# A change to a kernel

A Trainium2 kernel in Tile for eight cores. Each change is traced through the code before it is run; then its result is given, and at the end why.

## The inputs

From the reference program:

~~~python
D_MODEL = 1024
BATCH = 1
SEQ = 1024
DEPTH = 1
CHUNK = 64
MIX_WIDTH = D_MODEL
ATTN_WIDTH = MIX_WIDTH // 2
N_HEADS = 8
HEAD_DIM = ATTN_WIDTH // N_HEADS
POOL_WIDTH = MIX_WIDTH - ATTN_WIDTH
POOL_WINDOWS = (2, 4, 8, 16)
N_POOL_GROUPS = len(POOL_WINDOWS)
POOL_GROUP = POOL_WIDTH // N_POOL_GROUPS
IN_WIDTH = 3 * ATTN_WIDTH + N_HEADS + POOL_WIDTH
D_FF = -(-(8 * D_MODEL) // (3 * 256)) * 256
Q_BLOCK = 128
EPS = 1e-6
kernel_name = "fox_pool_hybrid_block"
_drawn_inputs = setup_float32
def setup_float32(seed: int = 0) -> dict:
    key = jax.random.key(0)
    ks = jax.random.split(key, 13)
    f32 = jnp.float32
    nrm = lambda k, shape, scale: jax.random.normal(k, shape, f32) * scale
    return {
        "x": jax.random.normal(ks[0], (BATCH, SEQ, D_MODEL), f32),
        "norm1_g": 1.0 + nrm(ks[1], (DEPTH, D_MODEL), 0.05),
        "w_in": nrm(ks[2], (DEPTH, D_MODEL, IN_WIDTH), D_MODEL ** -0.5),
        "b_forget": 2.0 + nrm(ks[3], (DEPTH, N_HEADS), 0.5),
        "w_pool": nrm(ks[4], (DEPTH, N_POOL_GROUPS, POOL_GROUP, POOL_GROUP), POOL_GROUP ** -0.5),
        "pool_scale": 1.0 + nrm(ks[5], (DEPTH, POOL_WIDTH), 0.1),
        "w_out": nrm(ks[6], (DEPTH, MIX_WIDTH, D_MODEL), MIX_WIDTH ** -0.5),
        "norm2_g": 1.0 + nrm(ks[7], (DEPTH, D_MODEL), 0.05),
        "w_gate": nrm(ks[8], (DEPTH, D_MODEL, D_FF), D_MODEL ** -0.5),
        "w_up": nrm(ks[9], (DEPTH, D_MODEL, D_FF), D_MODEL ** -0.5),
        "w_down": nrm(ks[10], (DEPTH, D_FF, D_MODEL), D_FF ** -0.5),
        "final_g": 1.0 + nrm(ks[11], (D_MODEL,), 0.05),
    }
def setup_float32(seed=0):
    import zlib
    import numpy as np
    out = dict(_drawn_inputs(seed))
    spreads = {}
    factors = {}
    for name, (base, spread) in spreads.items():
        noise = np.random.default_rng([zlib.crc32(name.encode()), seed]).standard_normal(out[name].shape)
        drawn = base * np.exp(spread * noise) if base else spread * noise
        out[name] = __import__('jax').numpy.asarray(drawn.astype(out[name].dtype))
    for name, factor in factors.items():
        out[name] = (out[name] * factor).astype(out[name].dtype)
    return out
def setup_inputs():
    return {k: jnp.asarray(v).astype(jnp.bfloat16) for k, v in setup_float32(0).items()}
~~~

## The kernel

This version passes the check below.

~~~python
import random
import numpy as np
import ml_dtypes
import concourse.bass as bass
from concourse import mybir
from concourse.libnrt import PhysicalAddress, get_dma_mask_from_physical, logical_to_physical_core_id
from concourse.kernels.custom_comms.mesh import tile_mesh_alltoall_device
BF = mybir.dt.bfloat16
F32 = mybir.dt.float32
ALU = mybir.AluOpType
ACT = mybir.ActivationFunctionType
AX = mybir.AxisListType
ET = mybir.EngineType
G8 = [list(range(8))]
EPS = 1e-6
NEG = -1e30
HF = 1408
NF = 11
FG = [(0, 2), (2, 2), (4, 2), (6, 2), (8, 2), (10, 1)]
def input_shard_spec():
    return {}
def _consts():
    p = np.arange(128)
    ident = np.eye(128, dtype=np.float32)
    bands = np.zeros((4, 128, 272), np.float32)
    for g, w in enumerate((2, 4, 8, 16)):
        t, s = p[:, None], p[None, :]
        inside = (t <= s) & (t >= s - w + 1)
        bands[g, :, 0:128] = inside / w - ident
        bands[g, :, 128:256] = inside / np.minimum(s + 1, w) - ident
        s16 = np.arange(16)[None, :]
        bands[g, :, 256:272] = (t - 128 >= s16 - w + 1) / w
    return bands.astype(ml_dtypes.bfloat16)
class Plan:
    LAT = {"T": 0.2, "V": 0.13, "S": 0.16, "P": 0.2, "D": 0.0}
    def __init__(self, banks, alloc, filler):
        self.ops, self.banks, self.alloc, self.filler, self.tiles = [], banks, alloc, filler, {}
        self.rank = 0
    def add(self, eng, dur, fn, r=(), w=(), ps=(), t0=0.0, lat=0.0):
        self.ops.append((eng, dur, fn, tuple(r), tuple(w), tuple(ps), t0, self.rank, lat))
    def graph(self):
        ops, n = self.ops, len(self.ops)
        deps = [set() for _ in range(n)]
        last_w, readers, self.users = {}, {}, {}
        for i, (eng, dur, fn, r, w, ps, t0, rank, lat) in enumerate(ops):
            for k in ps:
                self.users.setdefault(k, []).append(i)
            for k in r:
                if k in last_w:
                    deps[i].add(last_w[k])
                readers.setdefault(k, []).append(i)
            for k in w:
                if k in last_w:
                    deps[i].add(last_w[k])
                deps[i].update(readers.get(k, ()))
                last_w[k] = i
                readers[k] = []
            deps[i].discard(i)
        self.succ = [[] for _ in range(n)]
        for i in range(n):
            for d in deps[i]:
                self.succ[d].append(i)
        self.deps = deps
        self.tail = [0.0] * n
        for i in reversed(range(n)):
            self.tail[i] = ops[i][1] + ops[i][8] + max([self.tail[j] + self.LAT[ops[i][0]] for j in self.succ[i]], default=0.0)
    def simulate(self, prio, bucket, pe_free):
        ops, n = self.ops, len(self.ops)
        end, free = [None] * n, {"T": pe_free}
        missing = [len(d) for d in self.deps]
        ready = {i: ops[i][6] for i in range(n) if not missing[i]}
        uses_left = {k: len(u) for k, u in self.users.items()}
        uses_end = dict.fromkeys(self.users, 0.0)
        bank_of, bank_tile, order = {}, [None] * self.banks, []
        while ready:
            best = None
            for i, t in ready.items():
                eng, ps = ops[i][0], ops[i][5]
                t = max(t, free.get(eng, 0.0))
                bank = None
                if ps and ps[0] not in bank_of:
                    for b, k in enumerate(bank_tile):
                        tb = 0.0 if k is None else (None if uses_left[k] else uses_end[k] + 0.2)
                        if tb is not None and (bank is None or tb < bank[0]):
                            bank = (tb, b)
                    if bank is None:
                        continue
                    t = max(t, bank[0])
                cand = (int(t / bucket), prio[i], i, t, bank)
                if best is None or cand < best:
                    best = cand
            if best is None:
                return None
            _, _, i, t, bank = best
            eng, dur, ps = ops[i][0], ops[i][1], ops[i][5]
            if bank is not None:
                bank_of[ps[0]] = bank[1]
                bank_tile[bank[1]] = ps[0]
            order.append((i, t))
            del ready[i]
            free[eng] = end[i] = t + dur
            for k in ps:
                uses_left[k] -= 1
                uses_end[k] = max(uses_end[k], end[i])
            for j in self.succ[i]:
                missing[j] -= 1
                if not missing[j]:
                    ready[j] = max([ops[j][6]] + [end[d] + ops[d][8] + (0.06 if ops[d][0] == ops[j][0] else self.LAT[ops[d][0]]) for d in self.deps[j]])
        return max(end), order, bank_of
    def emit(self, pe_free=0.0, tries=300):
        self.graph()
        n, rng, best = len(self.ops), random.Random(7), None
        for step in range(tries):
            a, b, noise = rng.choice((0.0, 0.5, 1.0, 2.0, 4.0)), rng.choice((0.1, 0.25, 0.5)), (rng.choice((0.3, 1.0, 3.0)) if step > 15 else 0.0)
            prio = [a * 4.0 * self.ops[i][7] - self.tail[i] + noise * rng.random() for i in range(n)]
            got = self.simulate(prio, b, pe_free)
            if got is not None and (best is None or got[0] < best[0]):
                best = got
        _, order, bank_of = best
        print("PLANBEST", best[0])
        pe = pe_free
        for i, t in order:
            eng, dur, fn, r, w, ps, t0, rank, lat = self.ops[i]
            for k in ps:
                if k not in self.tiles:
                    self.tiles[k] = self.alloc(k, bank_of[k])
            if eng == "T":
                self.filler(t - pe)
                pe = t + dur
            fn()
        return best[0]
def on_chip(arm):
    rank = arm.logical % 8
    phys = [logical_to_physical_core_id(arm.logical - rank + r, arm.node_id_4, trn_type="TRN2") for r in range(8)]
    return rank, phys
def send_to_root(tc, dst, src, more):
    with tc.collective(replica_groups=G8, shared_outs=[dst], sems=2 + more) as cc:
        passed = cc.remote_sem_update_broadcast(cc.sems[2]).ins if more else None
        for arm in tc.SwitchCoreId([ET.Pool], n=256):
            rank, phys = on_chip(arm)
            masks = [get_dma_mask_from_physical(p, phys[0]) for p in phys]
            pa = PhysicalAddress.from_phys(phys[0])
            cc.remote_dma(dst[:, rank, :], src, remote_sem=cc.sems[rank // 4], pid=pa.pnc, routing_id=pa.rid, dma_engine_mask=masks[rank])
            if rank == 0:
                for h in range(2):
                    cc.wait_inc(cc.sems[h], sum(bin(m).count("1") for m in masks[4 * h:4 * h + 4]), acquire=[dst[:, 4 * h:4 * h + 4, :]])
        if more:
            cc.wait_inc(cc.sems[2], passed.remote_sem_inc(), acquire=[dst])
def send_to_partner(tc, dst, src):
    with tc.collective(replica_groups=G8, shared_outs=[dst], sems=2) as cc:
        passed = cc.remote_sem_update_broadcast(cc.sems[1]).ins
        for arm in tc.SwitchCoreId([ET.Pool], n=256):
            rank, phys = on_chip(arm)
            mask = get_dma_mask_from_physical(phys[rank], phys[rank ^ 1])
            pa = PhysicalAddress.from_phys(phys[rank ^ 1])
            cc.remote_dma(dst, src, remote_sem=cc.sems[0], pid=pa.pnc, routing_id=pa.rid, dma_engine_mask=mask)
            cc.wait_inc(cc.sems[0], bin(mask).count("1"), acquire=[dst])
        cc.wait_inc(cc.sems[1], passed.remote_sem_inc(), acquire=[dst])
def kernel(tc, ins, outs):
    nc = tc.nc
    bands_d = nc.inline_tensor(_consts(), name="cst_bands")
    pid = nc.sync.partition_id()
    x, w_in, w_out = ins["x"], ins["w_in"], ins["w_out"]
    V, S, T, P = nc.vector, nc.scalar, nc.tensor, nc.gpsimd
    with (
        tc.sbuf_pool(name="sb", bufs=1) as sb,
        tc.sbuf_pool(name="wk", bufs=2) as wk,
        tc.manual_schedule(engines={ET.SP, ET.PE, ET.Activation, ET.DVE}),
        tc.psum_pool(name="one", bufs=1) as pso,
        tc.psum_pool(name="fill", bufs=1) as psf,
        nc.allow_non_contiguous_dma(reason="column slices of the weights"),
    ):
        tile = lambda name, shape, dt: sb.tile(shape, dt, name=name)
        cb = tile("cb", [128, 384], BF)
        cf = tile("cf", [128, 256], F32)
        band = tile("band", [128, 272], BF)
        vt = tile("vt", [8, 128], BF)
        bfor = tile("bfor", [128, 1], BF)
        psc = tile("psc", [128, 1], BF)
        fing = tile("fing", [128, 1024], BF)
        g2b = tile("g2b", [128, 1024], BF)
        xown = tile("xown", [128, 1024], BF)
        xres = [tile(f"xres{h}", [128, 1024], BF) for h in range(2)]
        wuv = tile("wuv", [128, 8, 193], BF)
        wqk = tile("wqk", [128, 8, 128], BF)
        wpl = tile("wpl", [128, 64], BF)
        wo = [tile(f"wo{c}", [128, 8, 512], BF) for c in range(2)]
        wgu = [tile(f"wgu{i}", [128, 2, 8, n * 128], BF) for i, (_, n) in enumerate(FG)]
        wd = [tile(f"wd{c}", [128, NF, 512], BF) for c in range(2)]
        ident, m_qk, m_kq = cb[:, 0:128], cb[:, 128:256], cb[:, 256:384]
        D = nc.sync.dma_start
        wi = w_in[0].rearrange("(k p) c -> p k c", p=128)
        D(out=xown[:], in_=x[0, bass.ds(pid * 128, 128), :])
        D(out=vt[:], in_=ins["norm1_g"].rearrange("o (k p) -> (o k) p", p=128))
        D(out=wuv[:, :, 128:192], in_=wi[:, :, bass.ds(pid * 64 + 1024, 64)])
        D(out=wuv[:, :, 0:128], in_=wi[:, :, bass.ds((pid // 2) * 128 + 1544, 128)])
        D(out=wuv[:, :, 192:193], in_=wi[:, :, bass.ds(pid + 1536, 1)])
        D(out=wqk[:, :, 0:64], in_=wi[:, :, bass.ds(pid * 64, 64)])
        D(out=wqk[:, :, 64:128], in_=wi[:, :, bass.ds(pid * 64 + 512, 64)])
        D(out=bfor[:], in_=ins["b_forget"][0:1, bass.ds(pid, 1)].to_broadcast([128, 1]))
        S.preload_act_table_set("natural_log_exp_and_others")
        zz = tile("zz", [128, 512], BF)
        g1c = tile("g1c", [128, 8], F32)
        zero4 = tile("zero4", [128, 4], F32)
        epsc = tile("epsc", [128, 1], F32)
        qm = tile("qm", [67, 1024], BF)
        km = tile("km", [67, 1024], BF)
        hl = tile("hl", [128, 8, 3], BF)
        uv = tile("uv", [128, 8, 193], BF)
        bfor32 = tile("bfor32", [128, 1], F32)
        psc32 = tile("psc32", [128, 1], F32)
        hT = sb.tile([128, 2, 8, 4, 128], BF, name="hT", tag="hT")
        hsrc = tile("hsrc", [128, 2, 4, 128], BF)
        xs = tile("xs", [128, 1024], BF)
        zf, lf, cum, cneg, negp, negq, az, ee, ll = [tile(n, [128, 8], F32) for n in "zf lf cum cneg negp negq az ee ll".split()]
        negm = tile("negm", [128, 8], BF)
        pt = tile("pt", [128, 8, 1024], BF)
        at = tile("at", [128, 8, 64], BF)
        pooled = tile("pooled", [128, 1024], BF)
        ms = [tile(f"ms{h}", [128, 4, 2, 128], BF) for h in range(2)]
        mr = [tile(f"mr{h}", [128, 8, 128], BF) for h in range(2)]
        st = tile("st", [128, 16], F32)
        y = [tile(f"y{h}", [128, 1024], F32) for h in range(2)]
        yg = [tile(f"yg{h}", [128, 1024], F32) for h in range(2)]
        yb = [tile(f"yb{h}", [128, 1024], BF) for h in range(2)]
        h2T = [tile(f"h2T{h}", [128, 8, 128], BF) for h in range(2)]
        aT = [tile(f"aT{h}", [128, NF, 128], BF) for h in range(2)]
        pb = [tile(f"pb{h}", [128, 1024], BF) for h in range(2)]
        rb = [tile(f"rb{h}", [128, 1024], BF) for h in range(2)]
        ob = [tile(f"ob{h}", [128, 1024], BF) for h in range(2)]
        og = []
        V.memset(zz[:], 0.0)
        V.memset(cb[:, 0:128], 1.0)
        V.memset(cb[:, 128:384], 0.0)
        V.memset(cf[:, 0:128], 1.0)
        V.memset(cf[:, 128:256], -1.0)
        P.memset(epsc[:], EPS)
        sel = lambda t, op, fill, sign: P.affine_select(out=t, in_=t, pattern=[[-sign, 128]], compare_op=op, fill=fill, base=0, channel_multiplier=sign)
        sel(cb[:, 0:128], ALU.is_equal, 0.0, 1)
        sel(cb[:, 128:256], ALU.is_ge, NEG, 1)
        sel(cb[:, 256:384], ALU.is_ge, NEG, -1)
        sel(cf[:, 0:128], ALU.is_gt, 0.0, 1)
        P.memset(uv[:, :, 192:193], 1.0)
        P.memset(hl[:, :, 0:1], 1.0)
        P.memset(zero4[:], 0.0)
        V.memset(qm[64:67, :], 1.0)
        V.memset(qm[64:65, :], 0.0)
        fill = psf.tile([128, 512], F32, name="fill")
        def fill_pe(n):
            for _ in range(n):
                T.matmul(fill[:], zz[:, 0:128], zz[:], start=True, stop=True)
        fill_pe(9)
        pl = Plan(7, lambda k, b: pso.tile([128, 512], F32, name=k, tag=f"bank{b}"), lambda gap: fill_pe(int(max(0.0, gap) * 0.6 / 0.3)))
        tl = pl.tiles
        def rsqrt(out, tmp, in_):
            S.activation(tmp, in_, ACT.Ln, bias=epsc[:in_.shape[0]])
            S.activation(out, tmp, ACT.Exp, scale=-0.5)
        def square_sum(dst, src):
            junk = sb.tile([128, 1024], BF, name="junk", tag="junk")
            S.activation(junk[:src.shape[0], :src.shape[1]], src, ACT.Square, scale=1.0 / 32.0, accum_out=dst)
        def norm_rows():
            square_sum(st[:, 0:1], xown[:])
            rsqrt(st[:, 1:2], st[:, 2:3], st[:, 0:1])
            V.tensor_scalar(xs[:], xown[:], st[:, 1:2], None, ALU.mult)
            t = pso.tile([128, 512], F32, name="tp", tag="bank0")[:].bitcast(BF)
            for k in range(8):
                T.transpose(t[:, k * 128:(k + 1) * 128], xs[:, k * 128:(k + 1) * 128], ident)
            t3 = t.rearrange("p (h k s) -> p h k s", h=2, k=4)
            V.tensor_copy(hsrc[:, 0], t3[:, 0])
            S.copy(hsrc[:, 1], t3[:, 1])
            with tc.collective(replica_groups=G8, shared_outs=[hT[:]], sems=2) as cc:
                for h in range(2):
                    cc.remote_dma_broadcast_einops(hT[:, h].rearrange("p r k s -> p r (k s)"), hsrc[:, h].rearrange("p k s -> p (k s)"), remote_sem=cc.sems[h], repeat="R p f -> S p R f")
                for h in range(2):
                    cc.wait_inc(cc.sems[h], 16, acquire=[hT[:, h]])
        def gains(name, w, dur, arrive, on_pool):
            for k in range(8):
                e, E = ("P", P) if k in on_pool else ("V", V)
                pl.add(e, dur * (4 if e == "P" else 1), (lambda k, E: lambda: E.tensor_scalar(w[:, k, :], w[:, k, :], g1c[:, k:k + 1], None, ALU.mult))(k, E), r=["g1"], w=[f"{name}{k}"], t0=arrive)
        def proj_uvf(c):
            def mm(kh):
                p = tl[f"pv{c}"]
                for jj in range(2):
                    for k in range(4):
                        T.matmul(p[:, jj * 193:(jj + 1) * 193], hT[:, kh, 2 * c + jj, k, :], wuv[:, 4 * kh + k, :], start=(kh == 0 and k == 0 and jj == 0), stop=(kh == 1 and k == 3 and jj == 1))
            def p3():
                return tl[f"pv{c}"][:, 0:386].rearrange("p (j c) -> p j c", j=2)
            c2 = slice(2 * c, 2 * c + 2)
            for kh in range(2):
                pl.add("T", 0.82, (lambda kh: lambda: mm(kh))(kh), r=[f"hT{kh}"] + [f"wuv{4 * kh + k}" for k in range(4)] + ([f"pv{c}_0"] if kh else []), w=[f"pv{c}_{kh}"], ps=[f"pv{c}"])
            dep = [f"pv{c}_1"]
            pl.add("V", 0.13, lambda: V.tensor_scalar(zf[:, c2], p3()[:, :, 192], bfor32[:], None, ALU.add), r=dep + ["bfor"], w=[f"zf{c}"], ps=[f"pv{c}"])
            pl.add("S", 0.37, lambda: S.copy(uv[:, c2, 0:192], p3()[:, :, 0:192]), r=dep, w=[f"uv{c}"], ps=[f"pv{c}"])
        def proj_qk(c):
            sl = slice(c * 256, (c + 1) * 256)
            def mm(kh):
                p = tl[f"pq{c}"][:, 0:256].rearrange("p (r f) -> p r f", r=2)
                for k in range(4):
                    T.matmul(p, wqk[:, 4 * kh + k, :], hT[:, kh, 2 * c:2 * c + 2, k, :], start=(kh == 0 and k == 0), stop=(kh == 1 and k == 3))
            for kh in range(2):
                pl.add("T", 0.55, (lambda kh: lambda: mm(kh))(kh), r=[f"hT{kh}"] + [f"wqk{4 * kh + k}" for k in range(4)] + ([f"pq{c}_0"] if kh else []), w=[f"pq{c}_{kh}"], ps=[f"pq{c}"])
            pl.add("V", 0.33, lambda: V.tensor_scalar(qm[0:64, sl], tl[f"pq{c}"][0:64, 0:256], 0.125, None, ALU.mult), r=[f"pq{c}_1"], w=[f"q{c}"], ps=[f"pq{c}"])
            pl.add("S", 0.27, lambda: S.copy(km[0:64, sl], tl[f"pq{c}"][64:128, 0:256]), r=[f"pq{c}_1"], w=[f"k{c}"], ps=[f"pq{c}"])
        def decay(c):
            c2 = slice(2 * c, 2 * c + 2)
            pl.add("V", 0.07, lambda: V.scalar_tensor_tensor(az[:, c2], zf[:, c2], -1.0, zf[:, c2], ALU.mult, ALU.min), r=[f"zf{c}"], w=[f"az{c}"])
            pl.add("S", 0.1, lambda: S.activation(ee[:, c2], az[:, c2], ACT.Exp), r=[f"az{c}"], w=[f"ee{c}"])
            pl.add("S", 0.1, lambda: S.activation(ll[:, c2], ee[:, c2], ACT.Ln, bias=1.0), r=[f"ee{c}"], w=[f"ll{c}"])
            pl.add("V", 0.07, lambda: V.scalar_tensor_tensor(lf[:, c2], zf[:, c2], 0.0, ll[:, c2], ALU.min, ALU.subtract), r=[f"zf{c}", f"ll{c}"], w=[f"lf{c}"])
            pl.add("V", 0.07, lambda: V.tensor_tensor_scan(cum[:, c2], lf[:, c2], zero4[:, 0:2], 0.0 if c == 0 else cum[:, 2 * c - 1:2 * c], ALU.add, ALU.add), r=[f"lf{c}"] + ([f"cum{c - 1}"] if c else []), w=[f"cum{c}"])
            def mm():
                p = tl[f"pc{c}"]
                T.matmul(p[:, 0:2], cf[:, 0:128], lf[:, c2], start=True, stop=False)
                T.matmul(p[:, 0:2], cf[:, 128:256], cum[:, c2], start=False, stop=True)
            pl.add("T", 0.3, mm, r=[f"lf{c}", f"cum{c}"], w=[f"pc{c}"], ps=[f"pc{c}"])
            pl.add("V", 0.07, lambda: V.tensor_copy(hl[:, c2, 1], tl[f"pc{c}"][:, 0:2]), r=[f"pc{c}"], w=[f"hi{c}"], ps=[f"pc{c}"])
            pl.add("V", 0.07, lambda: V.tensor_tensor(hl[:, c2, 2], tl[f"pc{c}"][:, 0:2], hl[:, c2, 1], ALU.subtract), r=[f"pc{c}", f"hi{c}"], w=[f"lo{c}"], ps=[f"pc{c}"])
            pl.add("V", 0.07, lambda: V.tensor_copy(cneg[:, c2], tl[f"pc{c}"][:, 0:2]), r=[f"pc{c}"], w=[f"cn{c}"], ps=[f"pc{c}"])
            def rows():
                for j in range(2):
                    T.matmul(tl[f"pr{c}"][64:67, j * 128:(j + 1) * 128], hl[:, 2 * c + j, :], ident, start=True, stop=True)
            pl.add("T", 0.15, rows, r=[f"hi{c}", f"lo{c}"], w=[f"pr{c}"], ps=[f"pr{c}"])
            pl.add("S", 0.27, lambda: S.copy(km[64:67, c * 256:(c + 1) * 256], tl[f"pr{c}"][64:67, 0:256]), r=[f"pr{c}"], w=[f"kc{c}"], ps=[f"pr{c}"])
        def pass1(c):
            for i in (2 * c, 2 * c + 1):
                n = 128 * (i + 1)
                parts = [(0, n)] if n <= 512 else [(0, 512), (512, n)]
                for b, (lo, hi) in enumerate(parts):
                    key = f"s1_{i}_{b}"
                    last = hi == n
                    def mm(key=key, lo=lo, hi=hi, last=last, i=i):
                        s1 = tl[key]
                        T.matmul(s1[:, 0:hi - lo], qm[:, i * 128:(i + 1) * 128], km[:, lo:hi], start=True, stop=not last)
                        if last:
                            T.matmul(s1[:, hi - lo - 128:hi - lo], ident, m_qk, start=False, stop=True)
                    ks = [f"{a}{cc}" for cc in range(lo // 256, (hi + 255) // 256) for a in ("k", "kc")]
                    pl.add("T", (hi - lo + 128 * last) * 0.00053, mm, r=[f"q{c}", f"qr{c}"] + ks, w=[key], ps=[key])
                    dst = negm[:, i:i + 1] if len(parts) == 1 else (negp, negq)[b][:, i:i + 1]
                    pl.add("V", 0.07 + (hi - lo) / 960, (lambda dst, key, m: lambda: V.tensor_reduce(dst, tl[key][:, 0:m], AX.X, ALU.max, negate=True))(dst, key, hi - lo), r=[key], w=[f"ng{i}" if len(parts) == 1 else f"ng{i}_{b}"], ps=[key])
                if len(parts) == 2:
                    pl.add("V", 0.07, (lambda i: lambda: V.tensor_tensor(negm[:, i:i + 1], negp[:, i:i + 1], negq[:, i:i + 1], ALU.min))(i), r=[f"ng{i}_0", f"ng{i}_1"], w=[f"ng{i}"])
            def rows():
                for j in range(2):
                    T.matmul(tl[f"pm{c}"][64:65, j * 128:(j + 1) * 128], negm[:, 2 * c + j:2 * c + j + 1], ident, start=True, stop=True)
            pl.add("T", 0.15, rows, r=[f"ng{2 * c}", f"ng{2 * c + 1}"], w=[f"pm{c}"], ps=[f"pm{c}"])
            pl.add("V", 0.33, lambda: V.tensor_copy(qm[64:65, c * 256:(c + 1) * 256], tl[f"pm{c}"][64:65, 0:256]), r=[f"pm{c}"], w=[f"qr{c}"], ps=[f"pm{c}"])
        def pass2(c):
            for j in range(2 * c + 2):
                lo, hi = max(j * 128, c * 256), (c + 1) * 256
                diag = j >= 2 * c
                key = f"s2_{c}_{j}"
                def mm(key=key, lo=lo, hi=hi, diag=diag, j=j):
                    s2 = tl[key]
                    T.matmul(s2[:, 0:hi - lo], km[0:65, j * 128:(j + 1) * 128], qm[0:65, lo:hi], start=True, stop=not diag)
                    if diag:
                        T.matmul(s2[:, 0:128], ident, m_kq, start=False, stop=True)
                pl.add("T", (hi - lo + 128 * diag) * 0.00053, mm, r=[f"q{c}", f"qr{c}", f"k{j // 2}", f"kc{j // 2}"], w=[key], ps=[key])
                pl.add("S", 0.145 + (hi - lo) * 0.00083, (lambda key, lo, hi, j: lambda: S.activation(pt[:, j, lo:hi], tl[key][:, 0:hi - lo], ACT.Exp, bias=cneg[:, j:j + 1]))(key, lo, hi, j), r=[key, f"cn{j // 2}"], w=[f"pt{c}_{j}"], ps=[key])
        def pv_out(c):
            for i in (2 * c, 2 * c + 1):
                def mm(i=i):
                    o = tl[f"po{c}"][:, (i % 2) * 65:(i % 2 + 1) * 65]
                    for j in range(i + 1):
                        T.matmul(o, pt[:, j, i * 128:(i + 1) * 128], uv[:, j, 128:193], start=(j == 0), stop=(j == i))
                pl.add("T", 0.036 * (i + 1), mm, r=[f"pt{c}_{j}" for j in range(i + 1)] + [f"uv{cc}" for cc in range(c + 1)], w=[f"po{c}_{i}"], ps=[f"po{c}"])
            o3 = lambda: tl[f"po{c}"][:, 0:130].rearrange("p (j c) -> p j c", j=2)
            c2 = slice(2 * c, 2 * c + 2)
            rc = sb.tile([128, 2], F32, name=f"rc{c}")
            dep = [f"po{c}_{2 * c}", f"po{c}_{2 * c + 1}"]
            pl.add("V", 0.08, lambda: V.reciprocal(rc[:], o3()[:, :, 64]), r=dep, w=[f"rc{c}"], ps=[f"po{c}"])
            pl.add("V", 0.2, lambda: V.tensor_tensor(at[:, c2, :], o3()[:, :, 0:64], rc[:].unsqueeze(2).to_broadcast([128, 2, 64]), ALU.mult), r=dep + [f"rc{c}"], w=[f"at{c}"], ps=[f"po{c}"])
            def tp():
                t = tl[f"ta{c}"][:].bitcast(BF)
                for j in range(2):
                    T.transpose(t[0:64, j * 128:(j + 1) * 128], at[:, 2 * c + j, :], ident)
            pl.add("T", 0.15, tp, r=[f"at{c}"], w=[f"ta{c}"], ps=[f"ta{c}"])
            pl.add("V", 0.2, lambda: V.tensor_copy(ms[c // 2][0:64, 2 * (c % 2):2 * (c % 2) + 2, 0, :], tl[f"ta{c}"][:].bitcast(BF)[0:64, 0:256].rearrange("p (s f) -> p s f", s=2)), r=[f"ta{c}"], w=[f"ms{c}"], ps=[f"ta{c}"])
        def pool(c):
            def mm():
                pp = tl[f"pp{c}"]
                for jj in range(2):
                    j = 2 * c + jj
                    b = band[:, 128:256] if j == 0 else band[:, 0:128]
                    T.matmul(pp[:, jj * 128:(jj + 1) * 128], uv[:, j, 0:128], b, start=True, stop=(j == 0))
                    if j:
                        T.matmul(pp[:, jj * 128:jj * 128 + 16], uv[:, j - 1, 0:128], band[:, 256:272], start=False, stop=True)
            sl = slice(c * 256, (c + 1) * 256)
            pl.add("T", 0.25, mm, r=[f"uv{c}"] + ([f"uv{c - 1}"] if c else []), w=[f"pp{c}"], ps=[f"pp{c}"], t0=16.0)
            pl.add("S", 0.27, lambda: S.copy(pooled[:, sl], tl[f"pp{c}"][:, 0:256]), r=[f"pp{c}"], w=[f"pd{c}"], ps=[f"pp{c}"])
            pl.add("T", 0.15, lambda: T.matmul(tl[f"pw{c}"][64:128, 0:256], wpl[:], pooled[:, sl], start=True, stop=True), r=[f"pd{c}"], w=[f"pw{c}"], ps=[f"pw{c}"])
            pl.add("V", 0.35, lambda: V.tensor_scalar(ms[c // 2][64:128, 2 * (c % 2):2 * (c % 2) + 2, 0, :], tl[f"pw{c}"][64:128, 0:256].rearrange("p (s f) -> p s f", s=2), psc32[64:128, :], None, ALU.mult), r=[f"pw{c}", "psc"], w=[f"mp{c}"], ps=[f"pw{c}"])
        def exchange(h):
            def swap():
                for b in range(2):
                    V.tensor_copy(ms[h][:, :, 1, b * 64:(b + 1) * 64], ms[h][:, :, 0, (1 - b) * 64:(2 - b) * 64])
            pl.add("V", 0.3, swap, r=[f"{a}{c}" for c in (2 * h, 2 * h + 1) for a in ("ms", "mp")], w=[f"msx{h}"])
            pl.add("P", 0.3, lambda: tile_mesh_alltoall_device(tc, mr[h][:], ms[h][:].rearrange("p q b f -> p (q b) f"), "R p S f -> S p R f", replica_groups=G8), r=[f"msx{h}"], w=[f"mr{h}"], lat=2.0)
        def out_proj(h):
            for c in range(2):
                cs = slice(c * 512, (c + 1) * 512)
                for q in range(4):
                    def mm(c=c, q=q):
                        for r in (2 * q, 2 * q + 1):
                            T.matmul(tl[f"py{h}_{c}"][:], mr[h][:, r, :], wo[c][:, r, :], start=(r == 0), stop=(r == 7))
                    pl.add("T", 0.53, mm, r=[f"mr{h}", f"wo{c}"] + ([f"py{h}_{c}_{q - 1}"] if q else []), w=[f"py{h}_{c}_{q}"], ps=[f"py{h}_{c}"])
                pl.add("V", 0.6, (lambda c, cs: lambda: V.tensor_tensor(y[h][:, cs], tl[f"py{h}_{c}"][:], xres[h][:, cs], ALU.add))(c, cs), r=[f"py{h}_{c}_3"], w=[f"y{h}_{c}"], ps=[f"py{h}_{c}"])
                pl.add("S", 0.62, (lambda c, cs: lambda: square_sum(st[:, 4 + 6 * h + c:5 + 6 * h + c], y[h][:, cs]))(c, cs), r=[f"y{h}_{c}"], w=[f"sq{h}_{c}"])
            o = 4 + 6 * h
            pl.add("V", 0.07, lambda: V.tensor_tensor(st[:, o + 2:o + 3], st[:, o:o + 1], st[:, o + 1:o + 2], ALU.add), r=[f"sq{h}_0", f"sq{h}_1"], w=[f"sqs{h}"])
            pl.add("S", 0.29, lambda: rsqrt(st[:, o + 3:o + 4], st[:, o + 4:o + 5], st[:, o + 2:o + 3]), r=[f"sqs{h}"], w=[f"r2{h}"])
            for c in range(2):
                cs = slice(c * 512, (c + 1) * 512)
                pl.add("V", 0.6, (lambda cs: lambda: V.scalar_tensor_tensor(yb[h][:, cs], y[h][:, cs], st[:, o + 3:o + 4], g2b[:, cs], ALU.mult, ALU.mult))(cs), r=[f"r2{h}", f"y{h}_{c}"], w=[f"yb{h}_{c}"])
                def tp(c=c):
                    t = tl[f"t2{h}_{c}"][:].bitcast(BF)
                    for k in range(4):
                        T.transpose(t[:, k * 128:(k + 1) * 128], yb[h][:, (4 * c + k) * 128:(4 * c + k + 1) * 128], ident)
                pl.add("T", 0.28, tp, r=[f"yb{h}_{c}"], w=[f"t2{h}_{c}"], ps=[f"t2{h}_{c}"])
                pl.add("S", 0.48, (lambda c: lambda: S.copy(h2T[h][:, 4 * c:4 * c + 4, :], tl[f"t2{h}_{c}"][:].bitcast(BF)[:, 0:512].rearrange("p (k s) -> p k s", k=4)))(c), r=[f"t2{h}_{c}"], w=[f"h2T{h}_{c}"], ps=[f"t2{h}_{c}"])
        def gate_up(h):
            for i, (f0, n) in enumerate(FG):
                key = f"gu{h}_{i}"
                nn = n * 128
                for g in range(2):
                    for f in range(n):
                        def mm(key=key, g=g, f=f, i=i, nn=nn):
                            for k in range(8):
                                T.matmul(tl[key][:, g * 256 + f * 128:g * 256 + (f + 1) * 128], wgu[i][:, g, k, f * 128:(f + 1) * 128], h2T[h][:, k, :], start=(k == 0), stop=(k == 7))
                        pl.add("T", 0.53, mm, r=[f"h2T{h}_0", f"h2T{h}_1", f"wgu{i}"], w=[f"{key}_{g}_{f}"], ps=[key])
                eg = sb.tile([128, 256], F32, name=f"eg{i}", tag=f"eg{i % 2}")
                sg = sb.tile([128, 256], F32, name=f"sg{i}", tag=f"sg{i % 2}")
                tg = f"e{i % 2}"
                pl.add("S", 0.15 + nn * 0.00083, (lambda key, nn, eg: lambda: S.activation(eg[:, 0:nn], tl[key][:, 0:nn], ACT.Exp, scale=-1.0))(key, nn, eg), r=[f"{key}_0_{f}" for f in range(n)], w=[f"eg{i % 2}"], ps=[key])
                ek, sk = f"eg{i % 2}", f"sg{i % 2}"
                pl.add("V", 0.06 + nn / 1920, (lambda nn, eg: lambda: V.tensor_scalar(eg[:, 0:nn], eg[:, 0:nn], 3e38, 1.0, ALU.min, ALU.add))(nn, eg), r=[ek], w=[ek])
                pl.add("S", 0.15 + nn * 0.00083, (lambda nn, eg: lambda: S.activation(eg[:, 0:nn], eg[:, 0:nn], ACT.Ln))(nn, eg), r=[ek], w=[ek])
                pl.add("S", 0.15 + nn * 0.00083, (lambda nn, eg: lambda: S.activation(eg[:, 0:nn], eg[:, 0:nn], ACT.Exp, scale=-1.0))(nn, eg), r=[ek], w=[ek])
                pl.add("V", 0.07 + nn / 960, (lambda key, nn, eg, sg: lambda: V.tensor_tensor(sg[:, 0:nn], tl[key][:, 0:nn], eg[:, 0:nn], ALU.mult))(key, nn, eg, sg), r=[ek], w=[sk], ps=[key])
                pl.add("V", 0.07 + nn / 960, (lambda key, nn, sg, f0, n: lambda: V.tensor_tensor(aT[h][:, f0:f0 + n, :].rearrange("p f s -> p (f s)"), tl[key][:, 256:256 + nn], sg[:, 0:nn], ALU.mult))(key, nn, sg, f0, n), r=[f"sg{i % 2}"] + [f"{key}_1_{f}" for f in range(n)], w=[f"a{h}_{i}"], ps=[key])
        def down(h):
            o = 4 + 6 * h
            for c in range(2):
                cs = slice(c * 512, (c + 1) * 512)
                prev = []
                for i, (f0, n) in enumerate(FG):
                    def mm(c=c, f0=f0, n=n):
                        for f in range(f0, f0 + n):
                            T.matmul(tl[f"pd{h}_{c}"][:], aT[h][:, f, :], wd[c][:, f, :], start=(f == 0), stop=(f == NF - 1))
                    pl.add("T", 0.264 * n, mm, r=[f"a{h}_{i}", f"wd{c}"] + prev, w=[f"pd{h}_{c}_{i}"], ps=[f"pd{h}_{c}"])
                    prev = [f"pd{h}_{c}_{i}"]
                e = ("V", 0.6, V.tensor_copy) if c else ("S", 0.48, S.copy)
                pl.add(e[0], e[1], (lambda c, cs, cp: lambda: cp(pb[h][64:128, cs], tl[f"pd{h}_{c}"][64:128, :]))(c, cs, e[2]), r=prev, w=[f"pb{h}_{c}"], ps=[f"pd{h}_{c}"])
                pl.add("V", 0.6, (lambda c, cs: lambda: V.tensor_tensor(y[h][0:64, cs], tl[f"pd{h}_{c}"][0:64, :], y[h][0:64, cs], ALU.add))(c, cs), r=prev, w=[f"y{h}_{c}"], ps=[f"pd{h}_{c}"])
            pl.add("P", 0.3, lambda: send_to_partner(tc, rb[h][0:64, :], pb[h][64:128, :]), r=[f"pb{h}_0", f"pb{h}_1"], w=[f"rb{h}"], lat=1.6)
            for c in range(2):
                cs = slice(c * 512, (c + 1) * 512)
                pl.add("V", 0.6, (lambda cs: lambda: V.tensor_tensor(y[h][0:64, cs], y[h][0:64, cs], rb[h][0:64, cs], ALU.add))(cs), r=[f"rb{h}"], w=[f"y{h}_{c}"])
                pl.add("S", 0.62, (lambda c, cs: lambda: square_sum(st[0:64, o + c:o + c + 1], y[h][0:64, cs]))(c, cs), r=[f"y{h}_{c}"], w=[f"sq{h}_{c}"])
                pl.add("V", 0.6, (lambda cs: lambda: V.tensor_tensor(yg[h][0:64, cs], y[h][0:64, cs], fing[0:64, cs], ALU.mult))(cs), r=[f"y{h}_{c}"], w=[f"yg{h}_{c}"])
            pl.add("V", 0.07, lambda: V.tensor_tensor(st[0:64, o + 2:o + 3], st[0:64, o:o + 1], st[0:64, o + 1:o + 2], ALU.add), r=[f"sq{h}_0", f"sq{h}_1"], w=[f"sqs{h}"])
            pl.add("S", 0.29, lambda: rsqrt(st[0:64, o + 3:o + 4], st[0:64, o + 4:o + 5], st[0:64, o + 2:o + 3]), r=[f"sqs{h}"], w=[f"r2{h}"])
            pl.add("V", 0.3, lambda: V.tensor_scalar(ob[h][0:64, 0:512], yg[h][0:64, 0:512], st[0:64, o + 3:o + 4], None, ALU.mult), r=[f"yg{h}_0", f"r2{h}"], w=[f"ob{h}_0"])
            pl.add("S", 0.55, lambda: S.mul(ob[h][0:64, 512:1024], yg[h][0:64, 512:1024], st[0:64, o + 3:o + 4]), r=[f"yg{h}_1", f"r2{h}"], w=[f"ob{h}_1"])
            def finish():
                if not og:
                    og.append(sb.tile([128, 8, 1024], BF, name="og", tag="hT"))
                slot = og[0][64 * h:64 * h + 64]
                send_to_root(tc, slot, ob[h][0:64, :], h == 0)
                with tc.If(pid == 0):
                    od = outs[0][0, 512 * h:512 * h + 512, :].rearrange("(r f) d -> f r d", r=8)
                    for q in range(2):
                        nc.sync.dma_start(out=od[:, 4 * q:4 * q + 4, :], in_=slot[:, 4 * q:4 * q + 4, :])
            pl.add("P", 0.3, finish, r=[f"ob{h}_0", f"ob{h}_1"], w=[f"out{h}"], lat=6.0)
        def load(key, fn, gate, arrive):
            pl.add("D", 0.4, fn, r=gate, w=[key], lat=arrive)
        norm_rows()
        pl.add("T", 0.1, lambda: T.transpose(tl["tg"][:].bitcast(BF)[:, 0:8], vt[0:8, :], ident[0:8, 0:8]), w=["tg"], ps=["tg"], t0=5.8)
        pl.add("V", 0.08, lambda: V.tensor_copy(g1c[:], tl["tg"][:].bitcast(BF)[:, 0:8]), r=["tg"], w=["g1"], ps=["tg"])
        gains("wuv", wuv, 0.18, 7.4, (7,))
        gains("wqk", wqk, 0.16, 9.0, (6, 7))
        pl.add("V", 0.07, lambda: V.tensor_copy(bfor32[:], bfor[:]), w=["bfor"], t0=9.6)
        for h in range(2):
            pl.add("P", 0.1, lambda: None, w=[f"hT{h}"], t0=(11.2, 14.2)[h])
        def small_loads():
            D(out=band[:], in_=bands_d[bass.ds(pid // 2, 1), :, :].rearrange("o p f -> (o p) f"))
            D(out=psc[64:128, :], in_=ins["pool_scale"].rearrange("o (c u) -> (o c) u", u=1)[bass.ds(pid * 64, 64), :])
            D(out=wpl[:], in_=ins["w_pool"][0].rearrange("g c d -> c g d")[:, bass.ds(pid // 2, 1), bass.ds((pid % 2) * 64, 64)].rearrange("c o d -> c (o d)"))
            for h in range(2):
                D(out=xres[h][0:64, :], in_=x[0, bass.ds(pid * 64 + 512 * h, 64), :])
                D(out=xres[h][64:128, :], in_=x[0, bass.ds((pid // 2) * 128 - (pid % 2) * 64 + (64 + 512 * h), 64), :])
            D(out=g2b[:], in_=ins["norm2_g"][0:1, :].to_broadcast([128, 1024]))
        small_loads()
        wov = w_out[0].rearrange("(a r p) n -> a p r n", a=2, p=64)
        for c in range(2):
            for a in range(2):
                D(out=wo[c][64 * a:64 * a + 64], in_=wov[a, :, :, c * 512:(c + 1) * 512])
        half = (pid % 2) * HF
        def load_gu(i):
            f0, n = FG[i]
            for g, name in enumerate(("w_gate", "w_up")):
                D(out=wgu[i][:, g], in_=ins[name][0].rearrange("(k p) f -> p k f", p=128)[:, :, bass.ds(half + f0 * 128, n * 128)])
        def load_d(c):
            wv = ins["w_down"][0][bass.ds(half, HF), :].rearrange("(f p) n -> p f n", p=128)
            D(out=wd[c][:], in_=wv[:, :, c * 512:(c + 1) * 512])
            if c == 0:
                D(out=fing[:], in_=ins["final_g"].rearrange("(o d) -> o d", o=1).to_broadcast([128, 1024]))
        for i in range(6):
            load_gu(i)
        for c in range(2):
            load_d(c)
        pl.add("V", 0.07, lambda: V.tensor_copy(psc32[64:128, :], psc[64:128, :]), w=["psc"], t0=17.0)
        for c in range(4):
            pl.rank = c
            proj_uvf(c)
            proj_qk(c)
            decay(c)
            pass1(c)
            pass2(c)
            pv_out(c)
            pool(c)
            if c % 2:
                exchange(c // 2)
        for h in range(2):
            pl.rank = 4 + h
            out_proj(h)
            gate_up(h)
            down(h)
        pl.emit(pe_free=7.0)
~~~

## The check

Each version is built for the chip and then run in the instruction-level simulator with its race detector on. The run must end, and the outputs must be finite and agree with the reference within bounds. A version can fail by a data race, a semaphore race, a deadlock, NaN or inf, wrong values, a read of memory that it has not written, or a refusal by the build. The simulator fills memory that was never written with NaN and refuses most reads of bytes that still belong to an earlier tile. Tile gives a tile its slot at its first write; tiles of one tag take their slots in the order in which the code first writes them, while other ready work may be reordered; a deadlock over slots is found when the kernel is built. The race detector takes semaphore waits and drains, with what follows from them, as order. Queue order serves between TensorE's matmuls and transposes, except in the row-tile case below; on another engine it does not order a compute instruction's write after an earlier compute instruction's read, whatever the distance. It also counts as data races, when nothing orders them, two engines on one PSUM bank and 32-partition quadrant, reads included; two matmuls from different row tiles of one tiling mode into one bank and quadrant; and two Pool instructions in which different Q7 cores both read or both write the same 16 partitions, the cores being counted from each operand's start partition. A wait on an engine's compute instruction covers its earlier compute instructions. Most reads of SBUF or PSUM bytes last written under another tensor's name are refused, padding included.

## Change 1, to the kernel above

~~~diff
--- before.py
+++ after.py
@@ -32,7 +32,7 @@
         bands[g, :, 256:272] = (t - 128 >= s16 - w + 1) / w
     return bands.astype(ml_dtypes.bfloat16)
 class Plan:
-    LAT = {"T": 0.2, "V": 0.13, "S": 0.16, "P": 0.2, "D": 0.0}
+    LAT = {"T": 0.2, "V": 0.13, "S": 0.16, "P": 0.2, "D": 0.0, "O": 0.2}
     def __init__(self, banks, alloc, filler):
         self.ops, self.banks, self.alloc, self.filler, self.tiles = [], banks, alloc, filler, {}
         self.rank = 0
@@ -466,13 +466,10 @@
                     og.append(sb.tile([128, 8, 1024], BF, name="og", tag="hT"))
                 slot = og[0][64 * h:64 * h + 64]
                 send_to_root(tc, slot, ob[h][0:64, :], h == 0)
-                with tc.If(pid == 0):
-                    od = outs[0][0, 512 * h:512 * h + 512, :].rearrange("(r f) d -> f r d", r=8)
-                    for q in range(2):
-                        nc.sync.dma_start(out=od[:, 4 * q:4 * q + 4, :], in_=slot[:, 4 * q:4 * q + 4, :])
-            pl.add("P", 0.3, finish, r=[f"ob{h}_0", f"ob{h}_1"], w=[f"out{h}"], lat=6.0)
-        def load(key, fn, gate, arrive):
-            pl.add("D", 0.4, fn, r=gate, w=[key], lat=arrive)
+                od = outs[0][0, 512 * h:512 * h + 512, :].rearrange("(r f) d -> f r d", r=8)
+                for q in range(2):
+                    nc.sync.dma_start(out=od[:, 4 * q:4 * q + 4, :], in_=slot[:, 4 * q:4 * q + 4, :])
+            pl.add("O", 3.2, finish, r=[f"ob{h}_0", f"ob{h}_1"], w=[f"out{h}"], lat=4.0)
         norm_rows()
         pl.add("T", 0.1, lambda: T.transpose(tl["tg"][:].bitcast(BF)[:, 0:8], vt[0:8, :], ident[0:8, 0:8]), w=["tg"], ps=["tg"], t0=5.8)
         pl.add("V", 0.08, lambda: V.tensor_copy(g1c[:], tl["tg"][:].bitcast(BF)[:, 0:8]), r=["tg"], w=["g1"], ps=["tg"])
@@ -491,7 +488,7 @@
             D(out=g2b[:], in_=ins["norm2_g"][0:1, :].to_broadcast([128, 1024]))
         small_loads()
         wov = w_out[0].rearrange("(a r p) n -> a p r n", a=2, p=64)
-        for c in range(2):
+        def load_o(c):
             for a in range(2):
                 D(out=wo[c][64 * a:64 * a + 64], in_=wov[a, :, :, c * 512:(c + 1) * 512])
         half = (pid % 2) * HF
@@ -504,11 +501,29 @@
             D(out=wd[c][:], in_=wv[:, :, c * 512:(c + 1) * 512])
             if c == 0:
                 D(out=fing[:], in_=ins["final_g"].rearrange("(o d) -> o d", o=1).to_broadcast([128, 1024]))
-        for i in range(6):
-            load_gu(i)
-        for c in range(2):
-            load_d(c)
+        def load(key, dur, fn, gate):
+            pl.add("D", dur, fn, r=gate, w=[key], lat=2.0, t0=16.0)
+        def gate(h, dst):
+            pl.add("V", 0.07, lambda: V.tensor_copy(dst, mr[h][0:1, 0, 0:1]), r=[f"mr{h}"], w=[f"gate{h}"])
+            return [f"gate{h}"]
+        def early_loads():
+            for c in range(2):
+                load(f"wo{c}", 3.2, (lambda c: lambda: load_o(c))(c), [])
+            for i in range(2):
+                load(f"wgu{i}", 3.2, (lambda i: lambda: load_gu(i))(i), [])
+        def loads_after(h):
+            if h == 0:
+                g = gate(0, wgu[2][0:1, 0, 0, 0:1])
+                for i in (2, 3):
+                    load(f"wgu{i}", 3.2, (lambda i: lambda: load_gu(i))(i), g)
+            else:
+                g = gate(1, wgu[4][0:1, 0, 0, 0:1])
+                for i in (4, 5):
+                    load(f"wgu{i}", 3.2 if i == 4 else 1.6, (lambda i: lambda: load_gu(i))(i), g)
+                for c in range(2):
+                    load(f"wd{c}", 4.8, (lambda c: lambda: load_d(c))(c), g)
         pl.add("V", 0.07, lambda: V.tensor_copy(psc32[64:128, :], psc[64:128, :]), w=["psc"], t0=17.0)
+        early_loads()
         for c in range(4):
             pl.rank = c
             proj_uvf(c)
@@ -520,6 +535,7 @@
             pool(c)
             if c % 2:
                 exchange(c // 2)
+                loads_after(c // 2)
         for h in range(2):
             pl.rank = 4 + h
             out_proj(h)
~~~

### Trace

1. The hunks, in order.
- `Plan.LAT` gains `"O": 0.2`, a cost key for a new modelled resource.
- `finish` loses `with tc.If(pid == 0):`. Its two `nc.sync.dma_start` calls per half now run on every core and read `slot`, a view of `og` (tag `hT`, [128, 8, 1024] bf16). The op moves from "P" to "O" with duration 3.2 and latency 4.0. The old, unused `load` helper goes.
- The `wo` loop becomes `load_o(c)`, with the same access patterns.
- The immediate loads of `wgu` and `wd` become planned "D" ops. New helpers are `load`, `gate(h, dst)`, `early_loads` and `loads_after`. `gate` makes VectorE write one element of `wgu[2]` or `wgu[4]` from `mr[h]`.
- `early_loads()` runs before the chunk loop, and `loads_after(c // 2)` runs after each `exchange`.

2. Does `LAT` cover every use? `tail` reads `self.LAT[ops[i][0]]` only where successors exist, and `ready[j]` reads `self.LAT[ops[d][0]]`. Letters in use are T, V, S, P, D and O, and all are keys. `free.get(eng, 0.0)` accepts a new letter. The letter does not choose the engine of an instruction: `fn` names it, and `emit` treats only "T" specially. This closes.

3. Are the planned loads emitted before their readers? `load` writes the keys `wo0`, `wo1`, `wgu0..5`, `wd0` and `wd1`.
- Readers: `out_proj` has `r=[f"mr{h}", f"wo{c}"]`, `gate_up` has `f"wgu{i}"`, and `down` has `f"wd{c}"`.
- `graph` looks at `last_w` in add order. The early loads are added before the chunk loop, `loads_after(0)` at c=1, `loads_after(1)` at c=3, and the readers in the later `for h` loop. Every edge therefore exists.
- `emit` calls `fn()` in a topological order, so each DMA is traced before the matmul that reads its bytes.

4. `fing` has no key of its own. Who writes it before `yg` reads it? It is loaded inside `load_d(0)`, key `wd0`. The `yg` op reads `y{h}_{c}`, last written by the add that has `r=[f"rb{h}"]`. `rb{h}` needs `pb{h}_0`, which needs `pd{h}_0_5`, which needs `wd0`. Both values of c pass through `rb{h}`, so `fing` is traced first.

5. The gate: `V.tensor_copy(dst, mr[h][0:1, 0, 0:1])`.
- The source is [1, 1] bf16 in SBUF at partition 0, and the destination `wgu[2][0:1, 0, 0, 0:1]` is [1, 1] bf16. Element alignment holds and no PSUM is involved.
- `mr[h]` is filled by the all-to-all, and the op has `r=[f"mr{h}"]`, so it is traced afterwards.
- The DMA then overwrites the element: `load_gu(2)` with g=0 covers partition 0, k 0, column 0. Tile records the write after write and makes the DMA wait. For i=4 the same holds with `wgu[4]`. No stale gate value survives.

6. Can the gated loads deadlock the SP queue? SP is scheduled manually, in emission order. The wait ahead of `load_gu(2)` is for the gate, the gate is for exchange 0, and exchange 0 is for `ms0`. None of these needs a later SP instruction: the chunk computations read only tiles loaded before `pl.emit`, such as `wpl`, `band` and `psc`. The order is topological and equal on all cores, so a core waiting in exchange 0 waits for peers that reach it too. No cycle appears. The second gate is the same with exchange 1.

7. Late binding: `(lambda i: lambda: load_gu(i))(i)` fixes i, and `load_o` and `load_d` are wrapped likewise. `gate` takes h and dst as parameters. Nothing is mis-indexed. No tile is added or resized, so space is unchanged.

8. The output block. On each core `finish` now runs:
`send_to_root(tc, slot, ob[h][0:64, :], h == 0)` and then `nc.sync.dma_start(out=od[:, 4 * q:4 * q + 4, :], in_=slot[:, 4 * q:4 * q + 4, :])`.
Who writes `slot` on core 0? In `send_to_root` every rank issues `cc.remote_dma(dst[:, rank, :], src, ..., pid=pa.pnc, ...)` with `pa = PhysicalAddress.from_phys(phys[0])`. For rank 0..7 the destination is always the core `phys[0]`, column `rank`. On core 0 both halves [64h, 64h+64) × 8 × 1024 are filled, and the rank 0 arm waits on `cc.sems[0]` and `cc.sems[1]` with `acquire`. Core 0 is sound.

9. Who writes `slot` on core 3, a middle rank? Its arm sends `ob[0][0:64]` to core 0 and does no wait in the `rank == 0` branch. At h=0 it then waits for `cc.sems[2]`, raised by `remote_sem_update_broadcast`, which carries no data. No remote DMA of `send_to_root` has core 3 as its destination, and no local instruction writes `og`. Rank 7 is the same, and rank 1 too. At h=1 `more` is False, and these ranks have no `cc.wait_inc` in `send_to_root` at all.

10. What do those bytes hold on core 3? `og` is made with `tag="hT"` in a pool with `bufs=1`, so it takes the slot of `hT`. `hT` holds 2·8·4·128 = 8192 bf16, or 16,384 bytes per partition. `og` holds 8·1024 = 8192 bf16, also 16,384 bytes. The whole slot was filled on every core by the broadcast into `hT` in `norm_rows`. So on cores 1 to 7 the bytes were last written under the name `hT`. The DMA for h=0, q=0 reads `og[0:64, 0:4, :]`, which the simulator refuses as bytes of an earlier tile.

11. Could `shared_outs=[dst]` or `acquire=[dst]` count as a write there? They declare the tile to Tile for slots and order. The data written in memory is only what `remote_dma` delivers, and that goes to `phys[0]`. The printed lines hold no other writer. The removed `tc.If(pid == 0)` was the only thing that kept the other seven cores off this read.

12. Does another fault come earlier or compete? On cores 1 to 7 nobody writes `og` remotely, so no race with arrivals arises there. On core 0 the reads follow the acquires. Output values on core 0 would be right. Nothing in steps 2 to 7 fails before `out0`.

13. Weighing: the load regrouping and gates close in steps 3 to 7. The unguarded output DMA reads, on seven of eight cores and on every schedule, a tile that was never written there and whose bytes still belong to `hT`. The forecast is a refused read at the first output DMA of half 0 on a non-root core. The remaining doubt is whether the collective's declaration marks the tile as written on every core.

Verdict before the run: it reads memory that it has not written, or goes out of bounds (chance of passing: 12 in 100).

### Result

The version read memory that it had not written, or went out of bounds.

~~~text
concourse.bass_interp.WorkerFailure: Worker process crashed during simulation: 2 (exit code 1), 3 (exit code 1), 4 (exit code 1), 5 (exit code 1), 8 (exit code 1)
Worker 2 raised RuntimeError: Attempt to read data for sbuf tensor og_1847 (id: 112) accessed memory that's potentially conflicting with
- hT_153 (line 212, id: 40)
(The other workers' errors are in this exception's `raised`, and on stderr.)
~~~

## Trying a fix

Step 10 found it: worker 2's read of og_1847 (id 112) meets hT_153 (line 212, id 40), the slot's previous tile, because dropping `with tc.If(pid == 0):` in `finish` lets non-root cores read `slot`. The repair confines both output DMAs to core 0, where step 8 shows the data arrives.

~~~diff
--- before.py
+++ after.py
@@ -467,7 +467,8 @@
                 slot = og[0][64 * h:64 * h + 64]
                 send_to_root(tc, slot, ob[h][0:64, :], h == 0)
-                od = outs[0][0, 512 * h:512 * h + 512, :].rearrange("(r f) d -> f r d", r=8)
-                for q in range(2):
-                    nc.sync.dma_start(out=od[:, 4 * q:4 * q + 4, :], in_=slot[:, 4 * q:4 * q + 4, :])
+                with tc.If(pid == 0):
+                    od = outs[0][0, 512 * h:512 * h + 512, :].rearrange("(r f) d -> f r d", r=8)
+                    for q in range(2):
+                        nc.sync.dma_start(out=od[:, 4 * q:4 * q + 4, :], in_=slot[:, 4 * q:4 * q + 4, :])
             pl.add("O", 3.2, finish, r=[f"ob{h}_0", f"ob{h}_1"], w=[f"out{h}"], lat=4.0)
         norm_rows()
~~~

With the guard back, only core 0 reads `og`, after both acquired counts, and one `finish` serves both halves. No tile or count is added. Every planned load precedes `out0`, since `ob0` depends on all `wgu` and `wd` keys, so the branch cannot hold back a load. The remaining risk is a second fault in the gates or the new emission order that the early crash hid. Steps 3 to 7 speak against one. Chance of passing: 88 in 100.

The patched version passed the check.

The pass confirms that keeping both output DMAs on core 0 cures the fault, and no hidden second one showed. The guard is the original one, so only the change's unguarded store is given up. The planned loads, gates and "O" resource stay; no run tested any of them alone. The code shows no other place to mend, and the patched version was not run on a chip.

## Why change 1 failed

The rule that decides the case is the check's refusal to read bytes that still belong to an earlier tile. It applies core by core, and arrivals on core 0 give the other cores' copies of `og` no data. Before the change, `tc.If(pid == 0)` kept those copies unread.

On a chip, the code shows core 0's rows arriving before its reads, and the others storing stale `hT` values.

The trace in hindsight. Steps 9 and 10 decided it.

Step 8 is false in "the rank 0 arm waits on `cc.sems[0]` and `cc.sems[1]`": `cc.wait_inc` only announces the counts, and core 0's later reads of the acquired halves wait. Step 9 is false in "it then waits for `cc.sems[2]`": that call, which stands after the arms, holds no engine either; the core's later accesses of `dst` wait for that count, and so does the end of the kernel. Neither changes the finding.

The counts 8192 and 16,384 recount correctly. The doubt in step 13 is settled: declaring `shared_outs` does not mark the bytes as written. Step 6 rested on the unprinted body of `tile_mesh_alltoall_device`; the patched version, with the same loads and gates, was built and ran without a deadlock.

To carry over. When a guard such as `tc.If(pid == 0)` is removed around a read of a gathered tile, check for each core who writes that tile there, and which tile owned its slot before.
